# A change to a kernel

A Trainium2 kernel in raw Bass. Each change is traced through the code before it is run; then its result is given, and at the end why.

## The inputs

From the reference program:

~~~python
D_MODEL = 1024
BATCH = 1
SEQ = 1024
DEPTH = 2
N_MIXERS = 2
RMS_EPS = 1e-6
SB_HEADS = 8
SB_HEAD_DIM = D_MODEL // SB_HEADS
SB_WIDTH = SB_HEADS * SB_HEAD_DIM
Q_BLOCK = 128
HG_HEAD_K = 128
HG_HEADS = D_MODEL // HG_HEAD_K
HG_HEAD_V = D_MODEL // HG_HEADS
HG_KEY_WIDTH = HG_HEADS * HG_HEAD_K
HG_VALUE_WIDTH = HG_HEADS * HG_HEAD_V
CHUNK = 64
kernel_name = "hybrid_stickbreaking_hgrn2_trunk"
_drawn_inputs = setup_inputs
def setup_inputs(seed: int = 0) -> dict:
    key = jax.random.key(seed)
    ks = jax.random.split(key, 12)
    n_a = (DEPTH + 1) // 2
    n_b = DEPTH // 2
    def normal(k, shape, scale):
        return jax.random.normal(k, shape, jnp.float32) * scale
    return {
        "x": normal(ks[0], (BATCH, SEQ, D_MODEL), 1.0),
        "sb_norm": 1.0 + normal(ks[1], (n_a, D_MODEL), 0.02),
        "sb_w_in": normal(ks[2], (n_a, D_MODEL, 4 * SB_WIDTH), D_MODEL ** -0.5),
        "sb_q_gain": 1.0 + normal(ks[3], (n_a, SB_HEAD_DIM), 0.02),
        "sb_k_gain": 1.0 + normal(ks[4], (n_a, SB_HEAD_DIM), 0.02),
        "sb_w_out": normal(ks[5], (n_a, SB_WIDTH, D_MODEL), SB_WIDTH ** -0.5),
        "hg_norm": 1.0 + normal(ks[6], (n_b, D_MODEL), 0.02),
        "hg_w_in": normal(ks[7], (n_b, D_MODEL, 2 * HG_KEY_WIDTH + 2 * HG_VALUE_WIDTH), D_MODEL ** -0.5),
        "hg_o_gain": 1.0 + normal(ks[8], (n_b, HG_HEAD_V), 0.02),
        "hg_w_out": normal(ks[9], (n_b, HG_VALUE_WIDTH, D_MODEL), HG_VALUE_WIDTH ** -0.5),
        "hg_lb_logits": normal(ks[10], (DEPTH, HG_KEY_WIDTH), 0.1),
    }
def setup_inputs(seed=0):
    import zlib
    import numpy as np
    out = dict(_drawn_inputs(seed))
    spreads = {}
    factors = {'sb_norm': 4.118,
     'sb_q_gain': 8.0,
     'sb_k_gain': 8.0,
     'hg_norm': 3.879,
     'hg_o_gain': 5.51,
     'hg_lb_logits': 8.0}
    for name, (base, spread) in spreads.items():
        noise = np.random.default_rng([zlib.crc32(name.encode()), seed]).standard_normal(out[name].shape)
        drawn = base * np.exp(spread * noise) if base else spread * noise
        out[name] = __import__('jax').numpy.asarray(drawn.astype(out[name].dtype))
    for name, factor in factors.items():
        out[name] = (out[name] * factor).astype(out[name].dtype)
    return out
~~~

## The kernel

This version passes the check below. Parts that the changes do not touch are left out, as marked.

~~~python
from contextlib import ExitStack
import concourse.bass as bass
from concourse import mybir
ALU = mybir.AluOpType
ACT = mybir.ActivationFunctionType
AX = mybir.AxisListType
F32 = mybir.dt.float32
F32R = mybir.dt.float32r
I32 = mybir.dt.int32
P = 128
D_MODEL = 1024
SEQ = 1024
KT = D_MODEL // P
TILES = SEQ // P
HEADS = D_MODEL // P
# ... lines 16 to 23 left out
def build_trunk(nc, x, sb_norm, sb_w_in, sb_q_gain, sb_k_gain, sb_w_out,
# ... lines 25 to 32 left out
    with ExitStack() as ctx:
        def sb(name, shape, dt=F32, into=ctx):
            return into.enter_context(nc.sbuf_tensor(name, shape, dt))
        consts = {
            "ident": sb("ident", [P, P]),
# ... lines 38 to 51 left out
        m_in = [sb(f"m_in{i}", [P, HEADS, P]) for i in range(2)]
        row_loaded = [ctx.enter_context(nc.semaphore(f"row_loaded{r}")) for r in range(HEADS)]
        def link(tag, layer):
            def sem(name):
                return ctx.enter_context(nc.semaphore(f"{tag}_{name}"))
# ... lines 57 to 59 left out
                    "w_parts_stored": [sem(f"w_parts_stored{i}") for i in range(2)],
# ... lines 61 to 72 left out
        p_proj = [ctx.enter_context(nc.psum_tensor(f"p_proj{i}", [P, 4, P], F32)) for i in range(2)]
# ... lines 74 to 77 left out
        with ExitStack() as first_layer:
# ... lines 79 to 92 left out
            w_qf_hi = ctx.enter_context(nc.sbuf_tensor("w_qf_hi", [P, KT, 2, P], F32R, side="right"))
# ... lines 94 to 123 left out
        last = act.activation(hi, source, ACT.Copy)
# ... lines 125 to 128 left out
        last = dve.tensor_tensor(lo, source, hi.bitcast(F32), ALU.subtract)
# ... lines 130 to 149 left out
        cols = slice(half * HALF, (half + 1) * HALF)
# ... lines 151 to 186 left out
def load_raw_half(sp, m_in, w_out, link, group, j):
    i, cols = split_rows(j)
    if j >= 2:
        sp.wait_ge(link["w_parts_stored"][i], group * 64 + 32)
    rows = w_out[0][bass.ds((group * 2 + j // 2) * P, P), cols]
    sp.dma_start(flat(m_in[0])[:, cols], rows).then_inc(link["w_raw_loaded"][i], 16)
def split_half_hi(act, m_in, link, group, j):
    i, cols = split_rows(j)
    act.wait_ge(link["w_raw_loaded"][i], (group * 2 + j // 2) * 16 + 16)
    act.activation(flat(m_in[1])[:, cols].bitcast(F32R), flat(m_in[0])[:, cols],
                   ACT.Copy).then_inc(link["w_hi_made"], 1)
def split_half_lo(dve, m_in, link, group, j):
    _, cols = split_rows(j)
    dve.wait_ge(link["w_hi_made"], group * 4 + j + 1)
    dve.tensor_tensor(flat(m_in[0])[:, cols].bitcast(F32R), flat(m_in[0])[:, cols], flat(m_in[1])[:, cols],
                      ALU.subtract).then_inc(link["w_lo_made"], 1)
def store_half(sp, m_in, w_out, link, group, j):
    i, cols = split_rows(j)
    sp.wait_ge(link["w_lo_made"], group * 4 + j + 1)
    for part in range(2):
        sp.dma_start(w_out[1 + part][bass.ds((group * 2 + j // 2) * P, P), cols],
                     flat(m_in[1 - part])[:, cols]).then_inc(link["w_parts_stored"][i], 16)
def split_and_store(sp, m_in, w_out, link, group):
# ... lines 210 to 217 left out
    for i in range(2):
        sp.wait_ge(link["w_parts_stored"][i], group * 64 + 64)
def load_w_out(sp, w_hi, w_lo, w_out, link, r):
    for part, dst in ((1, w_hi), (2, w_lo)):
        sp.dma_start(dst[:, r, :].bitcast(F32), w_out[part][r * P:(r + 1) * P, :]).then_inc(link["row_loaded"][r], 16)
# ... lines 223 to 225 left out
def build_attention(nc, c, small_inputs, x, gain, stage, m_in, link, w_in, w_out, ut_hi, ut_lo,
                    w_qkv_hi, w_qkv_lo, w_gate_hi, w_gate_lo, parts, p_proj, p_pair, mixed, flips):
    Z_UNITS = [1, 1, 1, 1, 2, 2, 2, 2]
    ENDS = [sum(Z_UNITS[:i + 1]) for i in range(TILES)]
    UNITS = ENDS[-1]
    NAT, GATE = TILES, 2
    def unit_blocks(i, u):
        if i == 4:
            return (slice(0, 3), slice(3, 5))[u]
# ... lines 235 to 244 stand in the diff
                           3: [("scores", 0, 5)],
                           4: [("scores", 0, 6)],
                           5: [("scores", 0, 7)],
                           6: [("scores", 1, 0)],
# ... lines 249 to 254 stand in the diff
                          4: [("turn", 0, 5)],
                          5: [("outputs", 0, 2), ("turn", 0, 6)],
                          6: [("turn", 0, 7), ("scores", 1, 1)],
                          7: [("outputs", 1, 0)],
                          8: [("outputs", 1, 1)],
                          9: [("turn", 1, 4), ("scores", 1, 6), ("turn", 1, 5)]}}
    LAST = {"before": {0: [("scores", 0, 7), ("row", 0, 0), ("row", 0, 1), ("outputs", 0, 2), ("mixed", 0, 2),
                           ("turn", 0, 6), ("row", 0, 2), ("head7", 0, 0), ("row", 0, 3), ("row", 0, 4), ("turn", 0, 7),
# ... lines 263 to 272 stand in the diff
        def sb(name, shape, dt=F32):
            return ctx.enter_context(nc.sbuf_tensor("a_" + name, shape, dt))
        def psum(name, shape):
            return ctx.enter_context(nc.psum_tensor("a_" + name, shape, F32))
# ... lines 277 to 287 stand in the diff
        kt_lo = [sb(f"kt_lo{b}", [P, SEQ], F32R) for b in range(2)]
# ... lines 289 to 300 stand in the diff
        x_sum_sq = [sb(f"x_sum_sq{i}", [P, 1]) for i in range(2)]
        x_mean_sq = [sb(f"x_mean_sq{i}", [P, 1]) for i in range(2)]
        x_inv_rms = [sb(f"x_inv_rms{i}", [P, 1]) for i in range(2)]
# ... lines 304 to 310 stand in the diff
        second_loaded = sem("second_loaded")
        first_hi_ready = sem("first_hi_ready")
        first_ready = sem("first_ready")
# ... lines 314 to 317 left out
        sums_ready = sem("sums_ready")
# ... lines 319 to 326 left out
        z_done = sem("z_done")
        sigmoids_ready = sem("sigmoids_ready")
        scan_done = sem("scan_done")
# ... lines 330 to 336 stand in the diff
        o_done = sem("o_done")
        o_gated = sem("o_gated")
        o_stored = link["stored"]
# ... lines 340 to 348 left out
        normed_ready = sem("normed_ready")
        x_turned = sem("x_turned")
        ut_hi_ready = sem("ut_hi_ready")
# ... lines 352 to 361 stand in the diff
                        if what == "turn":
                            for u in range(Z_UNITS[tile]):
                                events.append(("w", first_head + d, ENDS[tile] - Z_UNITS[tile] + u))
            return events
        turn_alone = {event: at for at, event in enumerate(turn_events(FIRST, True, 0))}
        turn_of = {event: at for at, event in enumerate(turn_events(PLAIN, True, 0))}
# ... lines 368 to 377 left out
        def heads(eng, step):
# ... lines 379 to 383 left out
            step(HEADS - 3, 1, PLAIN, True)
            step(HEADS - 2, 0, SQUEEZED, True)
            step(HEADS - 1, 1, LAST, False)
        def known_first(h):
            return isinstance(h, int) and h <= 0
        def splits_rows(h):
# ... lines 390 to 395 stand in the diff
            return bank[:, 0:blocks, :].rearrange("p s (g i) -> p g s i", i=QUARTER)
        block = ctx.enter_context(nc.Block())
        @block.sync
        def _(sp):
            def load_out(r):
                if r < KT - 1:
                    sp.wait_ge(link["rows_free"], r + 1)
                else:
                    sp.wait_ge(proj_done, USES * HEADS)
                load_w_out(sp, ut_hi, ut_lo, w_out, link, r)
            def load(h, p):
# ... lines 407 to 441 stand in the diff
                             gated[b][:, :]).then_inc(o_stored, 16)
            def load_x(i):
                if i >= 2:
                    sp.wait_ge(normed_ready, 2 * (i - 1))
                sp.dma_start(x_tile[i % 2][:, :], x[i * P:(i + 1) * P, :]).then_inc(x_loaded[i % 2], 16)
            load_x(0)
            sp.dma_start(gain_rows, gain[0:1, :].to_broadcast([P, D_MODEL])).then_inc(gain_loaded, 16)
# ... lines 449 to 463 left out
            load(1, 3)
            sp.dma_start(c["o_gain"][:, :], small_inputs["o_gain"].rearrange("a d -> d a"),
                         allow_slow_non_contiguous=True).then_inc(small_loaded, 16)
            for layer in range(2):
# ... lines 468 to 482 stand in the diff
            store(HEADS - 2, 0)
            for p in (2, 3):
                sp.wait_ge(w_ready[p], HEADS)
# ... lines 486 to 492 left out
        def _(act):
            def split_hi(h, p):
                if not known_first(h):
                    act.wait_ge(proj_done, USES * (h - 1) + (NAT if p < 3 else USES))
                act.wait_ge(w_loaded[p], 16 * h + 16)
                dst = w_qkv_hi[:, :, p, :] if p < 3 else w_gate_hi[:, :, :]
                act.activation(dst, stage[p][:, :, :], ACT.Copy).then_inc(w_hi_ready[p], 1)
            def load(h, p):
                act.wait_ge(w_ready[p], h)
                load_columns(act, stage, w_in, h, p).then_inc(w_loaded[p], 16)
            def split_hi_half(p, u):
# ... lines 504 to 507 left out
                act.activation(w_qkv_hi[:, 4 * u:4 * u + 4, p, :], stage[p][:, 4 * u:4 * u + 4, :],
                               ACT.Copy).then_inc((first_hi_ready, w_hi_ready[p])[u], 1)
# ... lines 510 to 517 left out
            def stream_hi(i, halves=range(2)):
                for half in halves:
                    use = 2 * i + half
                    act.wait_ge(x_turned, use + 1)
                    act.activation(ut_hi[:, 4 * half:4 * half + 4, i * P:(i + 1) * P],
                                   p_z[use % 3][:, :].rearrange("p (a b) -> p a b", a=4),
                                   ACT.Copy).then_inc(ut_hi_ready, 1)
            def sigmoids(h, b, i):
                for u in range(Z_UNITS[i]):
                    blocks = unit_blocks(i, u)
                    width = (blocks.stop - blocks.start) * P
                    unit = ENDS[i] - Z_UNITS[i] + u
                    act.wait_ge(z_done, UNITS * h + unit + 1)
                    if u == 0:
                        act.wait_ge(rms_ready, TILES * h + i + 1)
# ... lines 533 to 538 stand in the diff
                            act.wait_ge(weights_turned, turned_units(h - 1, ENDS[i + 6]))
# ... lines 540 to 549 stand in the diff
                    elif what == "turn":
                        for u in range(Z_UNITS[tile]):
# ... lines 552 to 568 stand in the diff
                act.activation(parts["last_hi"][:, 4 * part:4 * part + 4, :],
                               gated[b][:, part * HALF:(part + 1) * HALF].rearrange("p (a b) -> p a b", b=P),
                               ACT.Copy).then_inc(link["last_hi_ready"], 1)
            def copy_weights(h, j, u, bank):
                unit = ENDS[j] - Z_UNITS[j] + u
                act.wait_ge(weights_turned, turned_units(h, unit + 1))
                act.wait_ge(o_done, PAIRS * h + j // 2)
                blocks = unit_blocks(j, u)
                act.activation(wt_hi[:, j % 2, :, blocks, :],
                               by_quarter(bank, blocks.stop - blocks.start), ACT.Copy).then_inc(wt_hi_ready, 1)
            def gate_sigmoids(n, nb, i, t):
                act.wait_ge(proj_done, USES * n + i + 1)
                if not (isinstance(n, int) and n < 2):
                    act.wait_ge(o_stored, 16 * (n - 1))
                act.activation(gated[nb][:, t * HALF:(t + 1) * HALF], p_wide[i % 2],
                               ACT.Sigmoid).then_inc(gate_sigmoid, 1)
            def step(h, b, plan, projects):
                n, nb = h + 1, 1 - b
                for i in range(USES):
# ... lines 588 to 595 left out
                    if projects and i >= 3 and i % 2 == 1:
                        m = (i - 3) // 2
                        act.wait_ge(qk_turned, PAIRS * n + m + 1)
                        if known_first(n) and m == 0:
                            act.wait_ge(dve_made, 1)
                        if not (isinstance(n, int) and n < 2):
                            act.wait_ge(z_done, UNITS * (n - 1))
                        bank = turn_bank(plan, ("qk", m))
                        cols = slice(2 * m * P, (2 * m + 2) * P)
                        act.activation(qt_hi[nb][:, cols], bank[:, 0:2, :].rearrange("p a b -> p (a b)"),
# ... lines 606 to 611 stand in the diff
                        if t >= 4 or not known_first(n):
                            act.wait_ge(qk_turned, PAIRS * n + (t - 4) // 2 + 1)
                            act.wait_ge(v_ready, NAT * n + t - 3)
                        act.activation(raw[t % 4][:, :, :],
                                       p_proj[i % 2][:, 0:3, :],
                                       ACT.Copy).then_inc(raw_ready, 1)
# ... lines 618 to 653 left out
        def _(dve):
            def split_lo(h, p):
# ... lines 656 to 660 left out
                dve.tensor_tensor(lo, stage[p][:, :, :], hi.bitcast(F32), ALU.subtract).then_inc(w_ready[p], 1)
            def split_lo_half(p, u):
# ... lines 663 to 666 left out
                dve.tensor_tensor(w_qkv_lo[:, 4 * u:4 * u + 4, p, :], stage[p][:, 4 * u:4 * u + 4, :],
                                  w_qkv_hi[:, 4 * u:4 * u + 4, p, :].bitcast(F32),
                                  ALU.subtract).then_inc((first_ready, w_ready[p])[u], 1)
# ... lines 670 to 681 left out
            def stream_lo(i, halves=range(2)):
                for half in halves:
                    use = 2 * i + half
                    dve.wait_ge(ut_hi_ready, use + 1)
                    part = (slice(None), slice(4 * half, 4 * half + 4), slice(i * P, (i + 1) * P))
                    dve.tensor_tensor(ut_lo[part], p_z[use % 3][:, :].rearrange("p (a b) -> p a b", a=4),
                                      ut_hi[part].bitcast(F32), ALU.subtract).then_inc(ut_ready, 1)
            def weigh(h, i):
                width = (i + 1) * P
                if known_first(h) and i == 0:
                    dve.wait_ge(pool_made, 8)
                dve.wait_ge(sigmoids_ready, UNITS * h + ENDS[i])
                chain = skip[i % 2][:, 0:width + 1][:, ::-1]
# ... lines 695 to 710 stand in the diff
                    head, half = of_head(h, b, d)
                    if what == "scores":
                        weigh(head, tile)
# ... lines 714 to 721 stand in the diff
                        split_mixed_lo(dve, m_in, parts, link, tile)
                    elif what == "head7":
                        last_head_lo(half, tile)
                    elif what == "turn":
                        for u in range(Z_UNITS[tile]):
                            event = w_event(plan, d, ENDS[tile] - Z_UNITS[tile] + u)
                            split_weights(head, tile, u, turn_bank(plan, event))
            def last_head_lo(b, part):
                dve.wait_ge(link["last_hi_ready"], part + 1)
                dve.tensor_tensor(parts["last_lo"][:, 4 * part:4 * part + 4, :],
# ... lines 732 to 742 stand in the diff
                blocks = unit_blocks(j, u)
                dve.tensor_tensor(wt_lo[:, j % 2, :, blocks, :], by_quarter(bank, blocks.stop - blocks.start),
                                  wt_hi[:, j % 2, :, blocks, :].bitcast(F32),
                                  ALU.subtract).then_inc(wt_ready, 1)
            def gate_outputs(h, b, g):
                dve.wait_ge(o_done, PAIRS * h + g + 1)
# ... lines 749 to 758 left out
            def step(h, b, plan, projects):
                n, nb = h + 1, 1 - b
                for i in range(USES):
# ... lines 762 to 770 left out
                    if known_first(n) and i == NAT:
# ... lines 772 to 774 left out
                        dve.tensor_tensor(c["logit_gap"][:, :], c["logits"][:, 1, :], c["logits"][:, 0, :],
                                          ALU.subtract).then_inc(dve_made, 1)
                    attend(h, b, plan, "before", i)
                    if projects and i >= 3 and i % 2 == 1:
                        m = (i - 3) // 2
                        dve.wait_ge(qk_hi_ready, PAIRS * n + m + 1)
                        if not (isinstance(n, int) and n < 2):
                            dve.wait_ge(z_done, UNITS * (n - 1))
                        bank = turn_bank(plan, ("qk", m))
                        cols = slice(2 * m * P, (2 * m + 2) * P)
                        dve.tensor_tensor(qt_lo[nb][:, cols], bank[:, 0:2, :].rearrange("p a b -> p (a b)"),
                                          qt_hi[nb][:, cols].bitcast(F32), ALU.subtract)
                        dve.scalar_tensor_tensor(out=kt_lo[nb][:, cols],
# ... lines 788 to 806 stand in the diff
                                          ALU.subtract).then_inc(v_ready, 1)
                    if projects and i == 3:
                        split_lo(n, 3)
                    if projects and i == 8 and not (isinstance(n, int) and n == HEADS - 1):
# ... lines 811 to 830 left out
        def _(pool):
# ... lines 832 to 841 left out
            pool.memset(c["ident"][:, :], 0.0).then_inc(pool_made, 1)
# ... lines 843 to 848 left out
            for i in range(2):
                pool.memset(skip[i][:, SEQ:SEQ + 1], 1.0).then_inc(pool_made, 1)
            pool.memset(diagonal[:, :], 0.0).then_inc(pool_made, 1)
            rms_of_x(1)
            def step(h, b, plan, projects):
# ... lines 854 to 856 left out
                for i in range(NAT):
                    if known_first(n) and i + 2 < TILES:
                        rms_of_x(i + 2)
                    if known_first(n) and i == NAT - 1:
                        pool.wait_ge(pool_made, 7)
                        pool.tensor_copy(diagonal[:, SEQ - P:SEQ], c["ident"][:, :]).then_inc(pool_made, 1)
                    rms = inv_rms[nb][i]
                    pool.wait_ge(sums_ready, 2 * (NAT * n + i) + 2)
                    if i >= 2 or not known_first(n):
                        pool.wait_ge(rms_ready, NAT * n + i - 1)
                    pool.tensor_tensor(mean_sq[i % 2][:, :], sum_sq[i % 2][:, :], c["head_eps"][:, 0:2],
                                       ALU.add).then_inc(mean_ready, 1)
                    pool.wait_ge(mean_ready, NAT * n + i + 1)
                    if not (isinstance(n, int) and n < 2):
                        pool.wait_ge(sigmoids_ready, UNITS * (n - 1))
                    pool.tensor_tensor(rms[:, 0:2], mean_sq[i % 2][:, :], c["minus_half"][:, 0:2],
                                       ALU.pow).then_inc(k_ready, 1)
                    pool.wait_ge(k_ready, 2 * (NAT * n + i) + 1)
                    pool.tensor_tensor(rms[:, 2:3], rms[:, 0:1], c["minus_one"][:, :], ALU.mult).then_inc(rms_ready, 1)
# ... lines 876 to 882 stand in the diff
        def _(pe):
            def bank_is_read(h, plan, event):
                events = turns_of(plan)
# ... lines 886 to 888 left out
                if at < 2:
                    if plan is not FIRST:
                        pe.wait_ge(qk_ready, PAIRS * (h + 1))
                        if plan is not PLAIN:
                            pe.wait_ge(wt_ready, UNITS * h)
                    return
                before = next(key for key, value in events.items() if value == at - 2)
                if before[0] == "w":
                    pe.wait_ge(wt_ready, UNITS * (h if before[1] == 0 else h + 1) + before[2] + 1)
                else:
                    pe.wait_ge(qk_ready, PAIRS * (h + 1) + before[1] + 1)
# ... lines 900 to 902 left out
            def turn_x(i):
                for half in range(2):
# ... lines 905 to 908 left out
                    for q in range(4):
                        kt = 4 * half + q
                        last = pe.transpose(p_z[use % 3][:, q * P:(q + 1) * P], normed[i % 2][:, kt * P:(kt + 1) * P],
                                            c["ident"][:, :])
                    last.then_inc(x_turned, 1)
            def turn_qk(h, m, plan):
                n = h + 1
                pe.wait_ge(k_ready, 2 * (NAT * n + 2 * m + 2))
                bank_is_read(h, plan, ("qk", m))
# ... lines 918 to 924 stand in the diff
                rows = slice(i * P, (i + 1) * P)
                for u in range(Z_UNITS[i]):
                    blocks = unit_blocks(i, u)
                    width = (blocks.stop - blocks.start) * P
                    unit = ENDS[i] - Z_UNITS[i] + u
                    bank = p_z[unit % 3]
                    if unit >= 3 or not known_first(h):
                        pe.wait_ge(sigmoids_ready, UNITS * h + unit - 2)
# ... lines 933 to 940 left out
            def turn_weights(h, plan, d, j):
                pe.wait_ge(weights_ready, TILES * of_head(h, 0, d)[0] + j + 1)
                for u in range(Z_UNITS[j]):
                    event = w_event(plan, d, ENDS[j] - Z_UNITS[j] + u)
                    bank_is_read(h, plan, event)
                    blocks = unit_blocks(j, u)
                    for s in range(blocks.start, blocks.stop):
                        last = pe.transpose(turn_bank(plan, event)[:, s - blocks.start, :],
# ... lines 949 to 955 stand in the diff
                    elif what == "outputs":
                        outputs(head, half, tile)
                    elif what == "turn":
                        turn_weights(h, plan, d, tile)
                    elif what == "row":
                        if tile == 0 and d == 0:
                            pe.wait_ge(gate_ready, GATE * HEADS)
                        if tile == 0 and d == 1:
                            pe.wait_ge(sigmoids_ready, UNITS * HEADS)
                        multiply_row(pe, (p_proj, p_pair)[d], parts, d, ut_hi, ut_lo, link, tile)
            def outputs(h, b, g):
                pe.wait_ge(wt_ready, UNITS * h + ENDS[2 * g + 1])
                pe.wait_ge(v_ready, NAT * h + 2 * g + 2)
                if g >= 1 or not known_first(h):
                    pe.wait_ge(o_gated, PAIRS * h + g)
# ... lines 971 to 978 left out
                last.then_inc(o_done, 1)
            def project_first():
                bank = p_proj[0][:, 0:3, :].rearrange("p a b -> p (a b)")
# ... lines 982 to 1005 left out
            def step(h, b, plan, projects):
                n, nb = h + 1, 1 - b
                for i in range(USES):
# ... lines 1009 to 1011 left out
                    if projects:
                        kind, t = projection(plan, i)
                        if i >= 2:
                            before, which = projection(plan, i - 2)
                            if before == "qkv":
                                pe.wait_ge(raw_ready, NAT * n + which + 1)
# ... lines 1018 to 1031 left out
                        for kt in range(KT):
                            if known_first(n) and i < TILES and kt == KT // 2:
                                pe.wait_ge(ut_ready, 2 * i + 2)
                            if i >= 3 and i % 2 == 1 and kt == (KT - 2 if plan is SQUEEZED and i == 9 else 2):
# ... lines 1036 to 1041 stand in the diff
                                                    ut_hi[:, kt, rows], ut_lo[:, kt, rows],
                                                    w_qkv_hi[:, kt, :, :].rearrange("p a b -> p (a b)"),
                                                    w_qkv_lo[:, kt, :, :].rearrange("p a b -> p (a b)"),
                                                    kt == 0, kt == KT - 1)
                            else:
                                cols = slice(t * HALF, (t + 1) * HALF)
# ... lines 1048 to 1061 left out
def build_output_projection(nc, tag, c, stage, m_in, link, mixed, w_hi, w_lo, residual, dst,
# ... lines 1063 to 1068 left out
    with ExitStack() as ctx:
        def sb(name, shape, dt=F32):
            return ctx.enter_context(nc.sbuf_tensor(f"{tag}_{name}", shape, dt))
        def sem(name):
            return ctx.enter_context(nc.semaphore(f"{tag}_{name}"))
# ... lines 1074 to 1076 left out
        if gain is not None:
            gain_rows = sb("gain_rows", [P, D_MODEL])
            normed = [sb(f"normed{i}", [P, D_MODEL]) for i in range(2)]
            squares = normed
# ... lines 1081 to 1277 left out
def build_hgrn(nc, c, stage, m_in, link, w, w_in, w_out, ut_hi, ut_lo,
               w_qf_hi, w_qf_lo, w_ig_hi, w_ig_lo, parts, p_proj, p_pair, mixed, residual):
    L = len(LEVELS)
    MASKED = L - 1
    SPLIT_AT = [3, 4, 6, 7]
    HALVES = SEQ // 2
    USES = 8
    BLOCK = 32
    PARTIALS = SEQ // BLOCK
    with ExitStack() as ctx:
        def sb(name, shape, dt=F32):
            return ctx.enter_context(nc.sbuf_tensor("g_" + name, shape, dt))
        def psum(name, shape):
            return ctx.enter_context(nc.psum_tensor("g_" + name, shape, F32))
        def sem(name):
            return ctx.enter_context(nc.semaphore("g_" + name))
# ... lines 1294 to 1303 left out
        scores = [rows[:, :].rearrange("p (m t) -> p m t", m=TILES) for rows in score_rows]
# ... lines 1305 to 1315 left out
        squares = [k_turned[:, i, :] for i in range(2)]
# ... lines 1317 to 1348 left out
        o_done = sem("o_done")
        o_ready = sem("o_ready")
        sums_ready = sem("sums_ready")
# ... lines 1352 to 1378 left out
        def known_first(h):
            return isinstance(h, int) and h <= 0
# ... lines 1381 to 1392 left out
        def _(sp):
# ... lines 1394 to 1399 left out
            def load(h, p):
# ... lines 1401 to 1403 left out
            def store(h):
                sp.wait_ge(out_ready, 2 * h + 2)
                sp.dma_start(mixed[bass.ds(h, 1), :, :].rearrange("o p s -> p (o s)"),
                             out_turned[:, :]).then_inc(out_stored, 16)
# ... lines 1408 to 1432 left out
        def _(act):
            def split_hi(h, p):
# ... lines 1435 to 1437 left out
                dst = (w_qf_hi if p < 2 else w_ig_hi)[:, :, p % 2, :]
# ... lines 1439 to 1444 left out
            def place_last(h, b):
                act.wait_ge(level_placed, MASKED * h + MASKED)
                act.wait_ge(level_done, L * h + L)
                bank = level_bank(L - 1)[:, :].rearrange("p (m t) -> p m t", m=TILES)
# ... lines 1449 to 1540 left out
        def _(dve):
# ... lines 1542 to 1606 left out
            def place(h, b, level):
                half = LEVELS[level]
                bank = level_bank(level)
# ... lines 1610 to 1640 left out
            def states(h, b, banks):
                for m in range(TILES - 1):
                    bank = banks[m // 4][:, m % 4, :]
# ... lines 1644 to 1653 left out
            def outputs(h, b):
# ... lines 1655 to 1773 left out
            dve.tensor_reduce(same_half[:, :], c["ident"][:, :].rearrange("p (n j) -> p n j", j=P // 2), AX.X,
                              ALU.add).then_inc(folds, 1)
# ... lines 1776 to 1816 left out
        def _(pe):
            def multiply_level(h, level):
# ... lines 1819 to 1823 left out
                bank = level_bank(level)[:, :].rearrange("p (e m t) -> p e m t", e=2, m=TILES // 2)
# ... lines 1825 to 1855 left out
            def mix_values(h, b):
                pe.wait_ge(last_placed, h + 1)
                pe.wait_ge(chunk_ready, h + 1)
                for u in range(2):
                    for m in range(4 * u, 4 * u + 4):
                        dst = p_misc[u][:, m % 4, :]
# ... lines 1862 to 2015 left out
~~~

## The check

Each version is built for the chip and then run in the instruction-level simulator with its race detector on. The run must end, and the outputs must be finite and agree with the reference within bounds. A version can fail by a data race, a semaphore race, a deadlock, NaN or inf, wrong values, a read of memory that it has not written, or a refusal by the build. The simulator fills memory that was never written with NaN and refuses most reads of bytes that still belong to an earlier tile.

## Change 1, to the kernel above

~~~diff
--- before.py
+++ after.py
@@ -235,10 +235,12 @@
         return slice(4 * u, min(4 * u + 4, i + 1))
     USES = NAT + GATE
     PAIRS = TILES // 2
-    FIRST = {"before": {}, "after": {}}
-    PLAIN = {"before": {i: ([("settle", 0, i - 2)] if i >= 2 else []) +
-                        ([("scores", 0, i)] if i < TILES else []) for i in range(USES)},
-             "after": {i: [("outputs", 0, (i - 3) // 2)] for i in range(3, USES, 2)}}
+    FIRST = {"before": {}, "mid": {}, "after": {}}
+    PLAIN = {"before": {i: [("scores", 0, i)] for i in range(TILES)},
+             "mid": {i: ([("outputs", 0, i // 2 - 2)] if i >= 4 and i % 2 == 0 else []) +
+                        ([("settle", 0, i - 2)] if i >= 2 else [("outputs", -1, PAIRS - 1)] if i == 0 else [])
+                     for i in range(USES)},
+             "after": {}}
     SQUEEZED = {"before": {0: [("scores", 0, 0), ("scores", 0, 1)],
                            1: [("turn", 0, 0), ("turn", 0, 1), ("scores", 0, 2), ("scores", 0, 3)],
                            2: [("turn", 0, 2), ("turn", 0, 3), ("scores", 0, 4)],
@@ -249,6 +251,7 @@
                            7: [("scores", 1, 2), ("turn", 1, 0), ("outputs", 0, 3), ("turn", 1, 1), ("scores", 1, 3)],
                            8: [("turn", 1, 2), ("turn", 1, 3), ("scores", 1, 4), ("scores", 1, 5)],
                            9: [("mixed", 0, 0), ("mixed", 0, 1)]},
+                "mid": {0: [("outputs", -1, PAIRS - 1)]},
                 "after": {1: [("outputs", 0, 0)],
                           2: [("outputs", 0, 1)],
                           3: [("turn", 0, 4)],
@@ -263,10 +266,12 @@
                            ("row", 0, 5), ("outputs", 0, 3), ("head7", 0, 1), ("mixed", 0, 3),
                            ("row", 0, 6)] +
                           [("row", 1, r) for r in range(HEADS - 1)]},
-            "after": {}}
+            "mid": {}, "after": {}}
     IN_ORDER = [("qkv", i) for i in range(NAT)] + [("gate", half) for half in range(GATE)]
     GATE_EARLY = IN_ORDER[:6] + [("gate", 0), ("qkv", 6), ("qkv", 7), ("gate", 1)]
-    SPLIT_AT = [1, 2, 3, 4]
+    SPLIT_AT = [1, 2, 4, 5]
+    OUTPUTS_AT = KT // 2
+    SPLITS_AFTER = {1: ("store", 0), 2: ("load", 2), 3: ("store", 1), 4: ("load", 3), 5: ("store", 2), 6: ("store", 3)}
     QUARTER = P // 4
     CARRIED = HEADS - 2
     with ExitStack() as ctx:
@@ -277,11 +282,9 @@
         def sem(name):
             return ctx.enter_context(nc.semaphore("a_" + name))
         raw = [sb(f"raw{i}", [P, 3, P]) for i in range(4)]
-        squares = [sb(f"squares{i}", [P, P]) for i in range(2)]
         sum_sq = [sb(f"sum_sq{i}", [P, 2]) for i in range(2)]
         mean_sq = [sb(f"mean_sq{i}", [P, 2]) for i in range(2)]
         inv_rms = [[sb(f"inv_rms{b}_{i}", [P, 3]) for i in range(TILES)] for b in range(2)]
-        k_scaled = [sb(f"k_scaled{i}", [P, P]) for i in range(4)]
         qt_hi = [sb(f"qt_hi{b}", [P, SEQ], F32R) for b in range(2)]
         qt_lo = [sb(f"qt_lo{b}", [P, SEQ], F32R) for b in range(2)]
         kt_hi = [sb(f"kt_hi{b}", [P, SEQ], F32R) for b in range(2)]
@@ -289,12 +292,12 @@
         v_hi = [sb(f"v_hi{b}", [P, TILES, P], F32R) for b in range(2)]
         v_lo = [sb(f"v_lo{b}", [P, TILES, P], F32R) for b in range(2)]
         gated = [sb(f"gated{b}", [P, SEQ]) for b in range(2)]
-        beta = [sb(f"beta{i}", [P, SEQ]) for i in range(2)]
+        beta = [sb(f"beta{i}", [P, (SEQ, SEQ, 6 * P)[i]]) for i in range(3)]
         skip = [sb(f"skip{i}", [P, SEQ + 1]) for i in range(2)]
         wt_hi = sb("wt_hi", [P, 2, 4, TILES, QUARTER], F32R)
         wt_lo = sb("wt_lo", [P, 2, 4, TILES, QUARTER], F32R)
         diagonal = sb("diagonal", [P, SEQ + 1])
-        x_tile = beta
+        x_tile = beta[0:2]
         normed = skip
         x_squares = m_in[0][:, :, :].rearrange("p a b -> p (a b)")
         gain_rows = m_in[1][:, :, :].rearrange("p a b -> p (a b)")
@@ -304,7 +307,9 @@
         p_wide = [bank[:, :, :].rearrange("p a b -> p (a b)") for bank in p_proj]
         p_z = [flat(bank) for bank in p_pair] + [psum("p_z2", [P, HALF])[:, :]]
         p_turn = [psum(f"p_turn{i}", [P, 4, P]) for i in range(2)]
-        p_o = psum("p_o", [P, 2, P])
+        p_both = psum("p_o", [P, 4, P])
+        p_o = p_both[:, 0:2, :]
+        p_squares = p_both[:, 2:4, :]
         w_loaded = [sem(f"w_loaded{p}") for p in range(4)]
         w_hi_ready = [sem(f"w_hi_ready{p}") for p in range(4)]
         w_ready = [sem(f"w_ready{p}") for p in range(4)]
@@ -330,7 +335,7 @@
         weights_ready = sem("weights_ready")
         flipped = sem("flipped")
         flip_stored = [sem(f"flip_stored{i}") for i in range(2)]
-        carried = [sem(f"carried{i}") for i in range(2)]
+        carried = [sem(f"carried{i}") for i in range(3)]
         weights_turned = sem("weights_turned")
         wt_hi_ready = sem("wt_hi_ready")
         wt_ready = sem("wt_ready")
@@ -352,10 +357,12 @@
         ut_ready = sem("ut_ready")
         def of_head(h, b, d):
             return (h, b) if d == 0 else (h + d, 1 - b)
+        def of_plan(plan, when, h, i):
+            return [entry for entry in plan[when].get(i, []) if entry[1] >= 0 or not known_first(h)]
         def turn_events(plan, projects, first_head):
             events = []
             for i in range(USES):
-                for when in ("before", "after"):
+                for when in ("before", "mid", "after"):
                     if when == "after" and projects and i >= 3 and i % 2 == 1:
                         events.append(("qk", (i - 3) // 2))
                     for what, d, tile in plan[when].get(i, []):
@@ -390,6 +397,13 @@
             return not isinstance(h, int)
         def is_carried(h):
             return not isinstance(h, int) or h < CARRIED
+        def weights_of(h, i):
+            return beta[i % 3] if is_carried(h) else beta[i % 2]
+        def flipped_blocks(h, i):
+            run = (i + 1) * QUARTER
+            return weights_of(h, i)[:, 0:4 * run].rearrange("p (g r) -> p g r", g=4)
+        def slot_of(t, i):
+            return t[:, i % 2, :, 0:i + 1, :].rearrange("p g s i -> p g (s i)")
         def turned_units(h, unit):
             return UNITS * (h - CARRIED) + unit
         def by_quarter(bank, blocks):
@@ -407,35 +421,32 @@
                 if not known_first(h):
                     sp.wait_ge(w_ready[p], h)
                 load_columns(sp, stage, w_in, h, p).then_inc(w_loaded[p], 16)
-            def carry(h, j):
+            def carry(h, j, group):
                 sp.wait_ge(flipped, TILES * h + j + 1)
+                if group is not None:
+                    for i in range(2):
+                        sp.wait_ge(link["w_parts_stored"][i], group * 64 + 64)
                 run = (j + 1) * QUARTER
                 sp.dma_start(flips[j, :, 0:4 * run], skip[j % 2][:, 0:4 * run]).then_inc(flip_stored[j % 2], 16)
                 sp.wait_ge(flip_stored[j % 2], 16 * (PAIRS * h + j // 2 + 1))
-                if j >= 2 or not known_first(h):
-                    sp.wait_ge(o_done, PAIRS * h + j // 2)
                 for c in range(4):
-                    dst = wt_lo[c * QUARTER:(c + 1) * QUARTER, j % 2, :, 0:j + 1, :].bitcast(F32)
-                    sp.dma_start(dst.rearrange("p g s i -> p g (s i)"),
+                    sp.dma_start(flipped_blocks(h, j)[c * QUARTER:(c + 1) * QUARTER, :, :],
                                  flips[j, :, c * run:(c + 1) * run].rearrange("(g p) r -> p g r", g=4)
-                                 ).then_inc(carried[j % 2], 16)
-            def carry_and_split(h, group):
-                load_raw_half(sp, m_in, w_out, link, group, 0)
-                load_raw_half(sp, m_in, w_out, link, group, 1)
-                carry(h, 0)
-                carry(h, 1)
-                store_half(sp, m_in, w_out, link, group, 0)
-                load_raw_half(sp, m_in, w_out, link, group, 2)
-                store_half(sp, m_in, w_out, link, group, 1)
-                load_raw_half(sp, m_in, w_out, link, group, 3)
-                carry(h, 2)
-                store_half(sp, m_in, w_out, link, group, 2)
-                carry(h, 3)
-                store_half(sp, m_in, w_out, link, group, 3)
-                for j in range(4, TILES):
-                    carry(h, j)
-                for i in range(2):
-                    sp.wait_ge(link["w_parts_stored"][i], group * 64 + 64)
+                                 ).then_inc(carried[j % 3], 16)
+            def carry_all(h, b, group, previous=None):
+                if group is not None:
+                    for i in range(2):
+                        load_raw_half(sp, m_in, w_out, link, group, i)
+                for j in range(TILES):
+                    carry(h, j, group if j == TILES - 1 else None)
+                    if j == 0 and previous is not None:
+                        store(previous, 1 - b)
+                    if group is not None and j in SPLITS_AFTER:
+                        what, part = SPLITS_AFTER[j]
+                        if what == "load":
+                            load_raw_half(sp, m_in, w_out, link, group, part)
+                        else:
+                            store_half(sp, m_in, w_out, link, group, part)
             def store(h, b):
                 sp.wait_ge(o_gated, PAIRS * h + PAIRS)
                 sp.dma_start(mixed[bass.ds(h, 1), :, :].rearrange("o p s -> p (o s)"),
@@ -468,15 +479,11 @@
                 sp.dma_start(c["logits"][:, layer, :],
                              small_inputs["logits"][layer].rearrange("(h d) -> d h", d=P),
                              allow_slow_non_contiguous=True).then_inc(small_loaded, 16)
-            for j in range(TILES):
-                carry(0, j)
-            store(0, 0)
+            carry_all(0, 0, None)
             with sp.Fori(0, 2) as pair:
                 for b in (1, 0):
-                    carry_and_split(pair * 2 + 2 - b, pair * 2 + 1 - b)
-                    store(pair * 2 + 2 - b, b)
-            for j in range(TILES):
-                carry(HEADS - 3, j)
+                    carry_all(pair * 2 + 2 - b, b, pair * 2 + 1 - b, pair * 2 + 1 - b)
+            carry_all(HEADS - 3, 1, None, HEADS - 4)
             store(HEADS - 3, 1)
             for k in range(2):
                 load_mixed_early(sp, m_in, mixed, link, k)
@@ -533,6 +540,12 @@
                         if is_carried(h) or h == CARRIED and i < 2:
                             if i >= 2 or not known_first(h):
                                 act.wait_ge(flip_stored[i % 2], 16 * (PAIRS * h + i // 2))
+                            if not is_carried(h):
+                                act.wait_ge(wt_ready, UNITS * (h - 1) + ENDS[6 + i])
+                            elif i >= 3:
+                                act.wait_ge(wt_ready, UNITS * h + ENDS[i - 3])
+                            elif not known_first(h):
+                                act.wait_ge(wt_ready, UNITS * (h - 1) + ENDS[(6, 7, 5)[i]])
                         elif i >= 2:
                             act.wait_ge(weights_turned, turned_units(h, ENDS[i - 2]))
                         else:
@@ -540,10 +553,10 @@
                     cols = slice(blocks.start * P, blocks.stop * P)
                     act.activation(skip[i % 2][:, cols], p_z[unit % 3][:, 0:width], ACT.Sigmoid,
                                    scale=inv_rms[b][i][:, 2:3])
-                    act.activation(beta[i % 2][:, cols], p_z[unit % 3][:, 0:width], ACT.Sigmoid,
+                    act.activation(weights_of(h, i)[:, cols], p_z[unit % 3][:, 0:width], ACT.Sigmoid,
                                    scale=inv_rms[b][i][:, 0:1]).then_inc(sigmoids_ready, 1)
             def attend(h, b, plan, when, i):
-                for what, d, tile in plan[when].get(i, []):
+                for what, d, tile in of_plan(plan, when, h, i):
                     head, half = of_head(h, b, d)
                     if what == "scores":
                         sigmoids(head, half, tile)
@@ -552,17 +565,16 @@
                             event = w_event(plan, d, ENDS[tile] - Z_UNITS[tile] + u)
                             copy_weights(head, tile, u, turn_bank(plan, event))
                     elif what == "settle":
-                        for u in range(Z_UNITS[tile]):
-                            settle_weights(head, tile, u)
+                        settle_weights(head, tile)
                     elif what == "mixed":
                         split_mixed_hi(act, m_in, parts, link, tile)
                     elif what == "head7":
                         last_head_hi(half, tile)
-            def settle_weights(h, j, u):
-                act.wait_ge(carried[j % 2], 64 * (PAIRS * h + j // 2 + 1))
-                blocks = unit_blocks(j, u)
-                act.activation(wt_hi[:, j % 2, :, blocks, :], wt_lo[:, j % 2, :, blocks, :].bitcast(F32),
-                               ACT.Copy).then_inc(wt_hi_ready, 1)
+            def settle_weights(h, j):
+                act.wait_ge(carried[j % 3], 64 * ((3, 3, 2)[j % 3] * h + j // 3 + 1))
+                if j >= 2 or not known_first(h):
+                    act.wait_ge(o_done, PAIRS * h + j // 2)
+                act.activation(slot_of(wt_hi, j), flipped_blocks(h, j), ACT.Copy).then_inc(wt_hi_ready, Z_UNITS[j])
             def last_head_hi(b, part):
                 act.wait_ge(proj_done, USES * HEADS)
                 act.wait_ge(o_gated, PAIRS * (HEADS - 1) + 2 * part + 2)
@@ -606,6 +618,7 @@
                                        ACT.Copy)
                         act.activation(kt_hi[nb][:, cols], bank[:, 2:4, :].rearrange("p a b -> p (a b)"),
                                        ACT.Copy, scale=c["qk_gain"][:, 0:1]).then_inc(qk_hi_ready, 1)
+                    attend(h, b, plan, "mid", i)
                     kind, t = projection(plan, i)
                     if projects and kind == "qkv":
                         act.wait_ge(proj_done, USES * n + i + 1)
@@ -695,16 +708,17 @@
                 dve.tensor_tensor_scan(chain, chain, diagonal[:, SEQ - width:SEQ + 1][:, ::-1], 0.0, ALU.mult,
                                        ALU.add).then_inc(scan_done, 1)
                 dve.wait_ge(scan_done, TILES * h + i + 1)
-                dve.tensor_tensor(beta[i % 2][:, 0:width], beta[i % 2][:, 0:width],
+                weights = weights_of(h, i)[:, 0:width]
+                dve.tensor_tensor(weights, weights,
                                   skip[i % 2][:, 1:width + 1], ALU.mult).then_inc(weights_ready, 1)
             def flip(h, i):
                 width = (i + 1) * P
                 dve.wait_ge(weights_ready, TILES * h + i + 1)
                 dve.transpose(skip[i % 2][:, 0:width].rearrange("p (c s i) -> p s c i", c=4, i=QUARTER),
-                              beta[i % 2][:, 0:width].rearrange("p (s c i) -> p s c i", c=4, i=QUARTER)
+                              weights_of(h, i)[:, 0:width].rearrange("p (s c i) -> p s c i", c=4, i=QUARTER)
                               ).then_inc(flipped, 1)
             def attend(h, b, plan, when, i):
-                order = plan[when].get(i, [])
+                order = of_plan(plan, when, h, i)
                 if plan is SQUEEZED and when == "after" and i == USES - 1:
                     order = [("turn", 1, 4), ("turn", 1, 5), ("scores", 1, 6)]
                 for what, d, tile in order:
@@ -714,8 +728,7 @@
                         if plan is PLAIN:
                             flip(head, tile)
                     elif what == "settle":
-                        for u in range(Z_UNITS[tile]):
-                            refine_weights(head, tile, u)
+                        refine_weights(head, tile)
                     elif what == "outputs":
                         gate_outputs(head, half, tile)
                     elif what == "mixed":
@@ -732,11 +745,10 @@
                                   gated[b][:, part * HALF:(part + 1) * HALF].rearrange("p (a b) -> p a b", b=P),
                                   parts["last_hi"][:, 4 * part:4 * part + 4, :].bitcast(F32),
                                   ALU.subtract).then_inc(link["last_ready"], 1)
-            def refine_weights(h, j, u):
-                dve.wait_ge(wt_hi_ready, UNITS * h + ENDS[j] - Z_UNITS[j] + u + 1)
-                part = (slice(None), j % 2, slice(None), unit_blocks(j, u), slice(None))
-                dve.tensor_tensor(wt_lo[part], wt_lo[part].bitcast(F32), wt_hi[part].bitcast(F32),
-                                  ALU.subtract).then_inc(wt_ready, 1)
+            def refine_weights(h, j):
+                dve.wait_ge(wt_hi_ready, UNITS * h + ENDS[j])
+                dve.tensor_tensor(slot_of(wt_lo, j), flipped_blocks(h, j), slot_of(wt_hi, j).bitcast(F32),
+                                  ALU.subtract).then_inc(wt_ready, Z_UNITS[j])
             def split_weights(h, j, u, bank):
                 dve.wait_ge(wt_hi_ready, UNITS * h + ENDS[j] - Z_UNITS[j] + u + 1)
                 dve.wait_ge(o_done, PAIRS * h + j // 2)
@@ -788,19 +800,20 @@
                                                  in0=bank[:, 2:4, :].rearrange("p a b -> p (a b)"),
                                                  scalar=c["qk_gain"][:, 0:1], in1=kt_hi[nb][:, cols].bitcast(F32),
                                                  op0=ALU.mult, op1=ALU.subtract).then_inc(qk_ready, 1)
+                    attend(h, b, plan, "mid", i)
                     kind, t = projection(plan, i)
                     if projects and kind == "qkv":
                         dve.wait_ge(raw_ready, NAT * n + t + 1)
                         if t >= 2 or not known_first(n):
                             dve.wait_ge(mean_ready, NAT * n + t - 1)
+                        if not (isinstance(n, int) and n < 2):
+                            dve.wait_ge(o_done, PAIRS * (n - 1))
                         if t >= 1 or not known_first(n):
                             dve.wait_ge(sums_ready, 2 * (NAT * n + t))
                         for part in range(2):
-                            dve.tensor_tensor_reduce(squares[part][:, :], raw[t % 4][:, part, :],
+                            dve.tensor_tensor_reduce(p_squares[:, part, :], raw[t % 4][:, part, :],
                                                      raw[t % 4][:, part, :], 1.0, 0.0, ALU.mult, ALU.add,
                                                      sum_sq[t % 2][:, part:part + 1]).then_inc(sums_ready, 1)
-                        if not (isinstance(n, int) and n < 2):
-                            dve.wait_ge(o_done, PAIRS * (n - 1))
                         dve.tensor_copy(v_hi[nb][:, t, :], raw[t % 4][:, 2, :]).then_inc(v_hi_ready, 1)
                         dve.wait_ge(v_hi_ready, NAT * n + t + 1)
                         dve.tensor_tensor(v_lo[nb][:, t, :], raw[t % 4][:, 2, :], v_hi[nb][:, t, :].bitcast(F32),
@@ -876,7 +889,7 @@
                     pool.wait_ge(raw_ready, NAT * n + i + 1)
                     if i >= 4 or not known_first(n):
                         pool.wait_ge(qk_turned, PAIRS * n + (i - 4) // 2 + 1)
-                    pool.tensor_tensor(k_scaled[i % 4][:, :], raw[i % 4][:, 1, :], rms[:, 1:2].to_broadcast([P, P]),
+                    pool.tensor_tensor(raw[i % 4][:, 1, :], raw[i % 4][:, 1, :], rms[:, 1:2].to_broadcast([P, P]),
                                        ALU.mult).then_inc(k_ready, 1)
             heads(pool, step)
         @block.tensor
@@ -918,7 +931,7 @@
                 bank = turn_bank(plan, ("qk", m))
                 for t in range(2):
                     pe.transpose(bank[:, t, :], raw[(2 * m + t) % 4][:, 0, :], c["ident"][:, :])
-                    last = pe.transpose(bank[:, 2 + t, :], k_scaled[(2 * m + t) % 4][:, :], c["ident"][:, :])
+                    last = pe.transpose(bank[:, 2 + t, :], raw[(2 * m + t) % 4][:, 1, :], c["ident"][:, :])
                 last.then_inc(qk_turned, 1)
             def scores(h, b, i):
                 pe.wait_ge(qk_ready, PAIRS * h + i // 2 + 1)
@@ -949,7 +962,7 @@
                                             beta[j % 2][:, s * P:(s + 1) * P], c["ident"][:, :])
                     last.then_inc(weights_turned, 1)
             def attend(h, b, plan, when, i):
-                for what, d, tile in plan[when].get(i, []):
+                for what, d, tile in of_plan(plan, when, h, i):
                     head, half = of_head(h, b, d)
                     if what == "scores":
                         scores(head, half, tile)
@@ -1036,6 +1049,8 @@
                                 turn_qk(h, (i - 3) // 2, plan)
                             if known_first(n) and i + 1 < TILES and kt == KT // 2:
                                 turn_x(i + 1)
+                            if kt == OUTPUTS_AT:
+                                attend(h, b, plan, "mid", i)
                             if kind == "qkv":
                                 rows = slice(t * P, (t + 1) * P)
                                 last = matmul_exact(pe, p_proj[i % 2][:, 0:3, :].rearrange("p a b -> p (a b)"),
~~~

### Trace

1. Hunks in order.
- Plans: `settle` and the PLAIN `outputs` move to a new "mid" slot, at projection `i`, `kt == OUTPUTS_AT` = 4. Tile 3 of the outputs moves to the next step as `("outputs", -1, 3)`. `SPLIT_AT` and `SPLITS_AFTER` change.
- SBUF: `squares` and `k_scaled` go, `beta` gains a third buffer of 6*P columns.
- PSUM: `p_both` [P, 4, P] holds `p_o` (0:2) and `p_squares` (2:4).
- Semaphore `carried` grows to 3. Helpers `of_plan`, `weights_of`, `flipped_blocks`, `slot_of`.
- SP: `carry` now lands in `beta`. `carry_all` interleaves loads and stores, and stores the previous head late.
- ACT: new `wt_ready` waits in `sigmoids`; `settle_weights` reads `beta` and writes `wt_hi`.
- DVE: `weigh`, `flip` and `refine_weights` use `weights_of`; squares go to `p_squares`; the `o_done` wait moves ahead of them.
- Pool: key scaling in place in `raw`. PE: reads `raw[..][:, 1, :]`; mid call.

2. Space. Removed per partition: `squares` 2*512 = 1024 bytes, `k_scaled` 4*512 = 2048. Added: 6*128*4 = 3072. The sum is unchanged. `p_both` is 4*128*4 = 2048 bytes, exactly one bank. So `p_o` and `p_squares` share a bank on all partitions.

3. `carried` counts. Tiles 0,3,6 / 1,4,7 / 2,5 give 3, 3, 2 per head, four DMAs of 16 each. Head 1, tile 5: 64*(2*1 + 1 + 1) = 256, which is the fourth tile on semaphore 2. This matches `(3, 3, 2)[j % 3] * h + j // 3 + 1`. Tile 5 needs 6*P columns, so `beta[2]` fits.

4. Can `beta` be overwritten too early? Tile `i` uses slot `i % 3`; for `i >= 3` the wait is `wt_ready` at `ENDS[i - 3]`, the refine of the slot's last user. For `i` = 0, 1, 2 the last users are 6, 7, 5, as in `(6, 7, 5)[i]`. Head 6 uses `beta[i % 2]` and waits for `ENDS[6]` and `ENDS[7]` of head 5. The DMA writes after `flipped`, so after the transpose has read `beta`. Closed.

5. Does the new order deadlock? ACT settles tile 2 at mid 4 and waits `o_done` 4h+1. PE reaches `outputs(h, 0)` at `i` = 4, `kt` = 4, needing `wt_ready` 4... here `ENDS[1]` = 2, given by refine 1 at DVE mid 3. Tile 4 at mid 6 needs outputs 1 at PE mid 6, whose weights came at mid 5 and whose `o_gated` 4h+1 came at DVE mid 4. Tile 6 at mid 8 repeats this. Tile 0 at mid 2 needs 4h, produced by `outputs(h-1, 3)` at mid 0. No cycle appears.

6. The late store: `carry_all` stores head h-1 after `carry(h, 0)`, and `gate_outputs(h-1, 3)` runs at DVE mid 0. Gate sigmoids of n = h+1 wait `o_stored` 16*(n-1), covering heads 0 to n-2, and head 7 is left to printed and unprinted stores. With `known_first(0)`, `of_plan` skips the -1 entry. Closed on the printed lines.

7. In-place key scaling. Pool waits `sums_ready` 2*(NAT*n+i)+2 through its earlier step, so the squares have read `raw[.., 1, :]`. PE waits `k_ready` 2*(NAT*n+2m+2), both scalings done. ACT refills `raw` only after `qk_turned`. Closed.

8. New sharing of a bank: PE writes `p_o` in `outputs`, DVE writes `p_squares` through `tensor_tensor_reduce`. Which waits keep them apart? For head h-1's last group, DVE waits `o_done, PAIRS * (n - 1)` = 4h before its squares. That closes mid 0.

9. Middle trip, PLAIN step h, `i` = 3 to 4. DVE at `i` = 3 performs mid first: `refine_weights(h, 1)`, incrementing `wt_ready` to 8-unit form UNITS*h+2 (UNITS is 12). Then it waits `raw_ready` NAT*n+4 and runs the two squares of t = 3. PE at `i` = 4 waits, for use 2, `raw_ready` NAT*n+3, issues kt 0 to 3, and then calls `outputs(h, 0)`. Its printed waits are `wt_ready` UNITS*h+2, `v_ready` NAT*h+2 (previous step) and `o_gated` 4h (given at DVE mid 0). None depends on the squares of t = 3.

Could another wait on PE imply them? `turn_qk` at `i` = 3 waits k_ready for t = 1; the one needing t = 3 is at `i` = 5, later. On the other side, DVE's squares of t = 3 need only proj_done for use 3, which PE has passed before `outputs(h, 0)`. The DVE wait `o_done` 4h does not name 4h+1. So neither direction is ordered. If DVE lags, PE is released by the refine that directly precedes the squares, so the overlap is likely rather than remote.

10. The same gap recurs. At `i` = 6, `outputs(h, 1)` waits `wt_ready` for `ENDS[3]` = 4, given at DVE mid 5 before the squares of t = 5, and `o_gated` 4h+1 from mid 4. In SQUEEZED, `outputs(6, 0)` follows projection 1 on PE, while DVE has `turn` 0 and 1 in "before" 1 and squares t = 1 afterwards. Squares of t = 4 are safe: they follow `proj_done` of use 4, and matmuls complete in order after the outputs.

11. Are disjoint columns enough? The Trainium skill's PSUM page says that a TensorE write and a VectorE write in one bank and quadrant at once raise a collision, even at disjoint columns, and that the VectorE write is mostly dropped. Both cover all 128 partitions, hence all four quadrants. Before the change `squares` lay in SBUF and no such pair existed. Lines 971 to 978 and 1018 to 1031 are left out; they are unchanged, and no printed line in either place waits on `sums_ready` from PE.

12. Weighing. Slots, counts, space and the progress of the engines close. The open fault is `p_squares` sharing the bank of `p_o`: `outputs(h, 0)` on PE against the t = 3 squares on DVE, from head 0's step on. A PSUM bank conflict is the forecast; a pass would require an ordering in unseen lines or a detector blind to disjoint columns of a bank.

Verdict before the run: it fails with a data race (chance of passing: 27 in 100).

### Result

The version failed with a data race.

~~~text
PsumBankConflict: PSUM bank conflict (core 0): PE WRITE(a_p_o) and the earlier DVE WRITE(a_p_o) both use PSUM bank 7, partitions 0-31, and nothing orders them: the earlier instruction is DVE instruction #134 and engine PE is only synchronized with DVE instructions through #131.
Prior Instruction I-2160 : DVE TENSOR_TENSOR_REDUCE out=[dt.float32@a_p_o_set+384:[[512, 128], [1, 128]], dt.float32@a_sum_sq1_set+1:[[2, 128], [1, 1]]] in=[dt.float32@a_raw3_set+128:[[384, 128], [1, 128]], dt.float32@a_raw3_set+128:[[384, 128], [1, 128]], 0, 1] isa_opcode=174 verify=True op_name=TENSOR_TENSOR_REDUCE rd1_en=True subdim=0 shape=CustomDveShape.TTSS imm2=0.0 row=1 perf_max=0 stateful=False 
Current Instruction I-4624 :  PE Matmult wait:S[a_v_ready]>=2 out=[dt.float32@a_p_o_set:[[512, 128], [1, 256]]] in=[dt.float32r@a_wt_hi_set:[[2048, 128], [256, 8], [1, 32]], dt.float32r@a_v_hi0_set:[[1024, 128], [1, 128]]] start_tensor_calc=True stop_tensor_calc=False tile_size=(128, 128) tile_position=(0, 0) 
~~~

## Trying a fix

Step 9 found it: `raw3` and `sum_sq1+1` identify DVE #134 as the t = 3 key square; PE's `v_ready` >= 2 identifies `outputs(0, 0)`. Squares need another home: `raw[t % 4][:, 2, :]`, dead after `v_lo`, suffices. This also clears step 10's cases and costs no SBUF.

~~~diff
--- before.py
+++ after.py
@@ -308,7 +308,5 @@
         p_z = [flat(bank) for bank in p_pair] + [psum("p_z2", [P, HALF])[:, :]]
         p_turn = [psum(f"p_turn{i}", [P, 4, P]) for i in range(2)]
-        p_both = psum("p_o", [P, 4, P])
-        p_o = p_both[:, 0:2, :]
-        p_squares = p_both[:, 2:4, :]
+        p_o = psum("p_o", [P, 2, P])
         w_loaded = [sem(f"w_loaded{p}") for p in range(4)]
         w_hi_ready = [sem(f"w_hi_ready{p}") for p in range(4)]
@@ -809,14 +807,15 @@
                         if not (isinstance(n, int) and n < 2):
                             dve.wait_ge(o_done, PAIRS * (n - 1))
-                        if t >= 1 or not known_first(n):
-                            dve.wait_ge(sums_ready, 2 * (NAT * n + t))
-                        for part in range(2):
-                            dve.tensor_tensor_reduce(p_squares[:, part, :], raw[t % 4][:, part, :],
-                                                     raw[t % 4][:, part, :], 1.0, 0.0, ALU.mult, ALU.add,
-                                                     sum_sq[t % 2][:, part:part + 1]).then_inc(sums_ready, 1)
                         dve.tensor_copy(v_hi[nb][:, t, :], raw[t % 4][:, 2, :]).then_inc(v_hi_ready, 1)
                         dve.wait_ge(v_hi_ready, NAT * n + t + 1)
                         dve.tensor_tensor(v_lo[nb][:, t, :], raw[t % 4][:, 2, :], v_hi[nb][:, t, :].bitcast(F32),
                                           ALU.subtract).then_inc(v_ready, 1)
+                        dve.wait_ge(v_ready, NAT * n + t + 1)
+                        for part in range(2):
+                            if part == 1 or t >= 1 or not known_first(n):
+                                dve.wait_ge(sums_ready, 2 * (NAT * n + t) + part)
+                            dve.tensor_tensor_reduce(raw[t % 4][:, 2, :], raw[t % 4][:, part, :],
+                                                     raw[t % 4][:, part, :], 1.0, 0.0, ALU.mult, ALU.add,
+                                                     sum_sq[t % 2][:, part:part + 1]).then_inc(sums_ready, 1)
                     if projects and i == 3:
                         split_lo(n, 3)
~~~

No square enters PSUM. The `v_ready` wait orders the `raw` read before its overwrite; the odd `sums_ready` count orders the two squares. ACT's refill follows them through `sums_ready`, `k_ready` and `qk_turned`. Counts and SBUF stay equal. The value copy still needs only earlier waits, so no cycle is added. The risk is a hidden second fault in the carried weights, or a left-out reader of `raw`. Chance of passing: 72 in 100.

The patched version passed the check.

The run confirms the cure in the simulator; the patched version was not run on a chip. The patch gives up PSUM squares and issues each tile's sums after its value split. "`raw3` and `sum_sq1+1` identify" overstates: t = 7 uses both names too, so t = 3 rests on step 9's order. The forecast's "left-out reader of `raw`" is a guess about unseen lines. In the printed lines no VectorE scratch write to the bank of `p_o` remains.

## Why change 1 failed

The message and the Trainium skill's PSUM page state the rule: bank and quadrant count, not address. Before the change the discarded squares lay in SBUF, so DVE needed no order against the head outputs for them.

A chip is at risk too (not run): by that page an overlap raises `PSUM_COLLISION`, status 1004, even at disjoint columns, though the square products themselves are never read in the printed lines.

The trace in hindsight. The forecast before the run of the change was right, and step 9 decided it. One slip there: "to 8-unit form UNITS*h+2"; `UNITS` is 12, so the value is 12h + 2, that is 2 for head 0.

Step 11 applied the bank and quadrant rule, and the result settles step 12's doubt about disjoint columns and unseen lines. Step 6 left head 7 to stores, but no printed `store` names it: `last_head_hi` and `last_head_lo` read its `gated` rows instead. The further gaps of step 10, t = 5 and the SQUEEZED t = 1, were not reached by a failing run; the patched version has neither, since its squares are in SBUF. Step 10's list is not complete: with `IN_ORDER`, `outputs(h, 2)` at `i` = 8 waits `wt_ready` for `ENDS[5]` = 8, given at DVE mid 7 before the squares of t = 7. The patch clears that case too. That version keeps the mid slots, rotation and in-place scaling, and passes the simulator.

To carry over. When scratch output of VectorE or ScalarE moves into the unused columns of a PSUM bank that another engine uses, check that every pair of accesses by two different engines to that bank and quadrant is ordered one way or the other, however disjoint the columns, and note whether the releasing increment comes before or after the scratch write.
